# A change to a kernel

A Trainium2 kernel in raw Bass. Each change is traced through the code before it is run; then its result is given, and at the end why.

## The inputs

From the reference program:

~~~python
D_MODEL = 1024
BATCH = 1
SEQ = 2048
DEPTH = 1
CHUNK = 64
WINDOW = 128
WINDOW_CHUNKS = WINDOW // CHUNK
N_Q_HEADS = 8
N_KV_HEADS = 2
Q_PER_KV = N_Q_HEADS // N_KV_HEADS
HEAD_DIM = 64
ATTN_WIDTH = N_Q_HEADS * HEAD_DIM
KV_WIDTH = N_KV_HEADS * HEAD_DIM
SSM_WIDTH = D_MODEL // 2
SSM_GROUP = 16
SSM_GROUPS = SSM_WIDTH // SSM_GROUP
SSM_STATE = 64
DT_MIN = 1e-3
DT_MAX = 1e-1
N_BRANCHES = 2
IN_WIDTH = ATTN_WIDTH + 2 * KV_WIDTH + SSM_WIDTH + N_BRANCHES * D_MODEL
D_FF = 2816
CONV_WIDTH = 3
REL_BUCKETS = 32
REL_MAX_DIST = 128
RMS_EPS = 1e-6
NEG_INF = -1e30
kernel_name = "hybrid_swa_sink_s5_convffn_block"
~~~

The reference program's inputs, by name, type and shape:

~~~text
x: float32 [1, 2048, 1024]
w_in: float32 [1, 1024, 3328]
attn_sinks: float32 [1, 8]
w_attn_branch: float32 [1, 512, 1024]
lam_re: float32 [1, 32, 64]
lam_im: float32 [1, 32, 64]
log_dt: float32 [1, 32]
ssm_b_re: float32 [1, 32, 64, 16]
ssm_b_im: float32 [1, 32, 64, 16]
ssm_c_re: float32 [1, 32, 16, 64]
ssm_c_im: float32 [1, 32, 16, 64]
ssm_d: float32 [1, 512]
w_glu: float32 [1, 512, 512]
b_glu: float32 [1, 512]
w_ssm_branch: float32 [1, 512, 1024]
w_out: float32 [1, 1024, 1024]
rel_bias: float32 [32, 8]
norm_mix: float32 [1, 1024]
norm_ffn: float32 [1, 1024]
w_up: float32 [1, 1024, 5632]
conv_w: float32 [1, 3, 5632]
conv_b: float32 [1, 5632]
w_down: float32 [1, 2816, 1024]
norm_final: float32 [1024]
~~~

## The kernel

This version passes the check below. Parts that the changes do not touch are left out, as marked.

~~~python
from contextlib import ExitStack
import numpy as np
import concourse.bass as bass
from concourse import mybir
F32 = mybir.dt.float32
F32R = mybir.dt.float32r
I32 = mybir.dt.int32
BF16 = mybir.dt.bfloat16
ALU = mybir.AluOpType
ACT = mybir.ActivationFunctionType
AX = mybir.AxisListType
P = 128
SEQ, D = 2048, 1024
T = 1024
BLOCKS = SEQ // T
HALF = 512
TT = T // P
KD = D // P
HD, QH = 64, 8
CH = 64
SW, SG, SC, SS = 512, 32, 16, 64
STEP = 8
PAIRS = SG // 2
# ... lines 24 to 27 left out
NREL = 3 * CH - 1
EPS = 1e-6
MASKED = -1e30
N_IN, N_GATE, N_GLU, N_AB, N_OUT = 10, 2 * KD, 2, KD, KD
# ... lines 32 to 38 left out
U_TABLES = 12
# ... lines 40 to 46 left out
TB_W, TB_C, TB_T, TB_V, TB_N = 0, 256, 512, 768, 1280
# ... lines 48 to 56 left out
def shape_constants():
    rel = np.arange(NREL) - (2 * CH - 1)
    onehot = (rel_bucket(rel)[None, :] == np.arange(32)[:, None]).astype(np.float32)
    eye = np.eye(P, dtype=np.float32)
    return onehot, eye
def build(nc, A):
    with ExitStack() as ctx:
        base_t = ctx.enter_context(nc.sbuf_tensor("arena", [P, ARENA // 4], F32))
        base = nc.sbuf_base - ARENA
        assert base >= 0 and base_t is not None
        def at(name, kib, shape, dt=F32):
            return nc.alloc_sbuf_tensor_at(name, [P] + shape, dt, offset=base + int(kib * K))
        def sem(name):
            return ctx.enter_context(nc.semaphore(name))
        def wait(eng, s, v):
            if not isinstance(v, int) or v > 0:
                eng.wait_ge(s, v)
        act_hi = at("act_hi", 0, [KD, T], F32R)
        act_lo = at("act_lo", 32, [KD, T], F32R)
        attn_hi = at("attn_hi", 64, [4, T], F32R)
        attn_lo = at("attn_lo", 80, [4, T], F32R)
        xres = at("xres", 64, [TT, D])
        xin = at("xin", 96, [TT, D])
        uT = at("uT", 96, [4, T])
        logit = [at(f"logit{i}", 112 + 4 * i, [8, P]) for i in range(2)]
        probT = [at(f"probT{i}", 120 + 4 * i, [8, P]) for i in range(2)]
        ytok = at("ytok", 112, [STEP, SW])
        ybr_hi = at("ybr_hi", 96, [4, T], F32R)
        ybr_lo = at("ybr_lo", 112, [4, T], F32R)
        qT = at("qT", 128, [T // CH, 4, CH])
# ... lines 87 to 93 stand in the diff
        s_rot = [at(f"s_rot{i}", s5s[i] + 1, [2, P]) for i in range(3)]
        s_tmp = [at(f"s_tmp{i}", s5s[i] + 2, [2, P]) for i in range(3)]
        s_scan = [at(f"s_scan{i}", s5s[i] + 3, [2, P]) for i in range(3)]
# ... lines 97 to 102 left out
        yT_hi = at("yT_hi", 144, [4, T], F32R)
        yT_lo = at("yT_lo", 160, [4, T], F32R)
        glu_s = [at(f"glu_s{i}", 128 + 2 * i, [HALF]) for i in range(2)]
        glu_y = [at(f"glu_y{i}", 132 + 2 * i, [HALF]) for i in range(2)]
        sig = [at(f"sig{i}", a, [T]) for i, a in enumerate((136, 140, 128, 132))]
# ... lines 108 to 122 left out
        pre = [at(f"pre{i}", 80 + 4.5 * i, [T + 2]) for i in range(2)]
        zc = [[at(f"z{n}{i}", 64 + 8 * n + 4 * i, [T]) for i in range(2)] for n in range(2)]
# ... lines 125 to 133 left out
        def keep(name, shape, dt=F32):
# ... lines 135 to 137 left out
            assert kept[0] * K <= ARENA
            return t
        ident = keep("ident", [P])
        kprev = keep("kprev", [CH])
        vprev = keep("vprev", [P])
        halo = keep("halo", [FT, 2, 2])
        convp = keep("convp", [FT, 2, 4])
# ... lines 145 to 148 left out
        gain = keep("gain", [KD])
        bglu = keep("bglu", [4])
        sink = keep("sink", [2, 2, 2])
        stat_x, stat_f, stat_o = ({n: keep(f"{n}_{which}", [TT]) for n in ("ssq", "var", "std", "rstd", "nt1", "nt2")}
# ... lines 153 to 162 left out
        ps = ctx.enter_context(nc.psum_tensor("ps", [P, 8, HALF], F32))
        raw_in = [sem(f"raw_loaded{i}") for i in range(2)]
        raw_free = [sem(f"raw_free{i}") for i in range(2)]
        hi_made = sem("w_hi_made")
# ... lines 167 to 172 stand in the diff
        set_evac = sem("setup_evacuated")
        s5_in = sem("s5_inputs_loaded")
        set_zero = sem("tables_zeroed")
        bias_st = sem("bias_table_stored")
# ... lines 177 to 185 left out
        sq_x, sq_f, sq_o = sem("x_squares_summed"), sem("ffn_squares_summed"), sem("out_squares_summed")
        var_x, var_f, var_o = sem("x_variance_ready"), sem("ffn_variance_ready"), sem("out_variance_ready")
        std_x, std_f, std_o = sem("x_std_ready"), sem("ffn_std_ready"), sem("out_std_ready")
# ... lines 189 to 192 left out
        proj_done = sem("projection_first_half_done")
        proj_evac = sem("projection_half_out")
# ... lines 195 to 264 left out
        chain_v = sem("dve_order")
# ... lines 266 to 298 left out
        def out_parts(blk):
            return 1 + sum(len(tail_parts(b)) for b in range(blk)) + blk
        FFN_PARTS = [(0, 4), (4, 6), (6, 7), (7, 8)]
# ... lines 302 to 313 left out
        def x_half(blk, h):
            return xnext[:, :, :] if blk and h == 0 else xin[:, 4 * h:4 * h + 4, :]
        class Order:
# ... lines 317 to 321 left out
            def settle(self, eng):
                eng.wait_ge(self.sem, self.n if self.reg is None else self.reg * self.per + self.n)
            def link(self, eng, ins):
                self.mark(ins)
                self.settle(eng)
            def enter(self, reg, per):
                self.reg, self.per, self.start = reg, per, self.n
            def leave(self, iters):
                assert self.n - self.start == self.per, (self.n - self.start, self.per)
# ... lines 331 to 338 left out
        def bc(ap, shape):
            return ap.to_broadcast(shape)
        def place(first, *named):
            out = []
            for name, shape in named:
                out.append(at("set_" + name, first, shape))
                first += (int(np.prod(shape)) * 4 + 31) // 32 * 32 / K
            return out
        per, vec, powers = [PAIRS], [PAIRS, SC], [PAIRS, STEP + 1]
        tcs, = place(64, ("tcs", [PAIRS, 2, NCH]))
# ... lines 349 to 355 stand in the diff
            152.5, ("pwr", powers), ("pwi", powers), ("rvr", [PAIRS, STEP]), ("rvi", [PAIRS, STEP]),
            ("lamr", per), ("lami", per), ("ldt", per))
        short = ("dt", "lrdt", "mag", "th", "k", "r", "half", "sh", "abr", "abi", "nr", "den", "rden", "cfr", "cfi", "e")
        sm = dict(zip(short, place(155, *((n, per) for n in short))))
        e2 = at("set_e2", 156, per, I32)
        long_ = ("sn", "cs", "t1", "t2", "q1r", "q1i", "q2r", "q2i")
        sm.update(zip(long_, place(157, *((n, per) for n in long_))))
        dskip, = place(157.5, ("dskip", [SG, SC]))
        cpi, = place(160, ("cpi", [PAIRS, STEP + 1, SC]))
# ... lines 365 to 377 stand in the diff
        def _(sp):
            def load(n, b, unit):
                wait(sp, raw_free[b], n)
                src = A["wu"][bass.ds(unit, 1)].rearrange("u p n -> (u p) n")
                sp.dma_start(w_raw[b][:, :], src).then_inc(raw_in[b], 16)
            def store_state_output():
                sp.wait_ge(set_dve, 5)
                for g in range(2):
                    rows = slice(SS * g, SS * g + SS)
                    for ri, cp in enumerate((cpr, cpi)):
                        lo = TB_V + ri * 256 + g * P
                        sp.dma_start(A["tables"][:, rows, lo:lo + P].rearrange("g p n -> p g n"),
                                      cp[rows, :, 1:, :].rearrange("p a t c -> p a (t c)")).then_inc(v_st, 16)
            def store_first_order():
                sp.wait_ge(set_dve, 6)
                sp.wait_ge(set_zero, 16 * 5)
                for g in range(2):
                    for s in range(STEP):
                        lo = TB_T + g * P + s * SC
                        sp.dma_start(A["tables"][:, s * SC:(s + 1) * SC, lo:TB_T + g * P + P].rearrange("g p n -> p g n"),
                                      kmat[0:SC, :, g, 0:P - s * SC]).then_inc(set_out, 16)
            def load_pair(i, c):
                for n in range(2):
                    src = A["wu"][bass.ds(i * 4 + (U_UP + 2 * c + n), 1)].rearrange("u p n -> (u p) n")
                    sp.dma_start(pair_raw[c % 2][n][:, :, :].rearrange("p k n -> p (k n)"), src).then_inc(pair_in[c % 2], 16)
            def store_ff(blk, i, c):
                sp.wait_ge(ff_done, i * 2 + (blk * FT + c + 1))
                dst = A["ff"][bass.ds(i * 2 + c, 1)].rearrange("u p t -> (u p) t")
                sp.dma_start(dst, zc[0][c % 2][:, :]).then_inc(ff_st[c % 2], 16)
            def load_down(blk, i, c, k0):
                sp.wait_ge(raw_free[c % 2], i * 2 + (blk * (UNITS // 2) + U_FFN // 2 + c // 2))
                src = A["wu"][bass.ds(i * 4 + (U_DN + c - k0), 1)].rearrange("u p n -> (u p) n")
                sp.dma_start(w_raw[c % 2][:, :], src).then_inc(raw_in[c % 2], 16)
            def load_ff(blk, i, c, p):
                if not isinstance(i, int) or c >= 4:
                    sp.wait_ge(ff_ready, i * 4 + (blk * ITEMS + c - 3))
                src = A["ff"][bass.ds(i * 4 + (c - p * FT), 1)].rearrange("u p t -> (u p) t")[:, p * HALF:(p + 1) * HALF]
                sp.dma_start(ff_raw[c % 4], src).then_inc(ffr_in[c % 4], 16)
            def ffn_traffic(blk):
                x2 = A["x2"].rearrange("(n p) d -> p n d", p=P)
# ... lines 418 to 449 left out
                for k in range(4, 8):
# ... lines 451 to 454 left out
                    if k == 7:
# ... lines 456 to 460 left out
                        if blk + 1 < BLOCKS:
                            load_x(sp, blk + 1)
# ... lines 463 to 469 left out
                with sp.Fori(6, 11) as i:
                    for c in range(4):
                        load_down(blk, i, c, FT)
# ... lines 473 to 483 stand in the diff
                    for g in range(2):
                        rows = slice(SS * g, SS * g + SS)
                        for ri in range(2):
# ... lines 487 to 493 stand in the diff
                    store_first_order()
                first = U_TABLES // 2 + 1 if blk == 0 else 0
                with sp.Fori(first, U_FFN // 2) as i:
                    for b in range(2):
                        load(i + blk * (UNITS // 2), b, i * 2 + b)
                ffn_traffic(blk)
            sp.wait_ge(set_zero, 16 * 5)
            sp.wait_ge(bias_st, 16)
# ... lines 502 to 505 left out
        def _(pool):
# ... lines 507 to 510 left out
            def split(n_slot, n_all, b, hi, lo):
                pool.wait_ge(raw_in[b], n_slot * 16 + 16)
                pool.sem_inc(apart, 1)
                nc.gpsimd.tensor_copy(hi, w_raw[b][:, :]).then_inc(hi_made, 1)
                pool.wait_ge(hi_made, n_all + 1)
                nc.gpsimd.tensor_tensor(lo, w_raw[b][:, :], f(hi), ALU.subtract).then_inc(w_ready, 1)
# ... lines 517 to 522 left out
            for blk in range(BLOCKS):
# ... lines 524 to 539 left out
                def half(j, i, c):
# ... lines 541 to 559 left out
                half(W12, 0, 1)
                def period(i, c):
                    here = isinstance(i, int)
                    if not here or c:
                        half(W22, i, c)
                    if not here or c + 1 < FT:
                        half(S1, i, c + 1)
                        half(S2, i, c + 1)
                    if not here or c + 2 < FT:
                        half(W11, i, c + 2)
                        half(W12, i, c + 2)
                    if not here or c + 1 < FT:
                        half(S3, i, c + 1)
                        half(S4, i, c + 1)
# ... lines 574 to 594 left out
        def _(act):
            order = Order(chain_a)
            def copy(out, in_, s=None, n=1, **kw):
                ins = nc.scalar.activation(out, in_, kw.pop("func", ACT.Identity), **kw)
# ... lines 599 to 623 stand in the diff
                act.wait_ge(set_zero, 16 * 5)
                for hp in range(2):
                    src = heads[hp][:, CH - 1:CH - 1 + CH * (NREL - 1)].rearrange("g (q r) -> q g r", q=CH)
                    rows = slice(CH * hp, CH * hp + CH)
                    act.dma_start(bias[rows, 2, :, :], src[:, :, 0:2 * CH]).then_inc(bias_in, 16)
                    act.dma_start(bias[rows, 1, :, 0:CH], src[:, :, CH:2 * CH]).then_inc(bias_in, 16)
                    act.dma_start(bias[rows, 1, :, CH:], src[:, :, 0:CH]).then_inc(bias_in, 16)
                    if blk == 0:
                        act.dma_start(bias[rows, 0, :, 0:CH], src[:, :, CH:2 * CH]).then_inc(bias_in, 16)
            def store_phases():
                act.wait_ge(set_dve, 3)
                act.dma_start(A["tables"][:, :, TB_C:TB_T].rearrange("g p n -> p g n"),
                              tcs[:, :, :, :].rearrange("p a b n -> p a (b n)")).then_inc(set_out, 16)
            def state_input():
                act.wait_ge(set_out, 16)
                for j in range(8):
                    act.wait_ge(set_pe, 1 + j + 1)
                    copy(wt[:, 2 * j:2 * j + 2].rearrange("p a b n -> p (a b n)"), ps[:, 2 + j % 4, :], set_evac, 1)
                act.wait_ge(set_evac, 9)
                act.dma_start(A["tables"][:, :, TB_W:TB_C].rearrange("g p n -> p g n"),
                              wt[:, :, :, :].rearrange("p a b n -> p a (b n)")).then_inc(set_out, 16)
            def first_order():
                for j in range(4):
                    act.wait_ge(set_pe, 9 + j + 1)
                    for g in range(2):
                        copy(kmat[0:SC, 4 * j:4 * j + 4, g, :], ps[0:SC, 4 + 2 * (j % 2) + g, :].rearrange("p (a n) -> p a n", a=4),
                             set_evac if g else None)
            def square(src, stat, i, sq, count):
                wait(act, sq, count - 1)
                nc.scalar.activation(junk[i % 2][:, :].bitcast(BF16), src, ACT.Square,
                                     accum_out=stat["ssq"][:, i:i + 1]).then_inc(sq, 1)
            def root(stat, var, std, count, lo, hi):
                act.wait_ge(var, count)
                copy(stat["std"][:, lo:hi], stat["var"][:, lo:hi], std, 1, func=ACT.Sqrt)
            def transposed_hi(blk, h):
                for n in range(8 * h, 8 * h + 8):
# ... lines 660 to 669 stand in the diff
                act.wait_ge(dn_evac, blk * TT + i + 1)
                square(xres[:, i, :], stat_o, i, sq_o, blk * TT + i)
            def store_out(blk, i):
                act.wait_ge(o_ready, blk * TT + i + 1)
# ... lines 674 to 687 stand in the diff
                    dst = (qT[:, 8 * h:8 * h + 8, u, :] if u < 4 else kT[:, CH + h * HALF:CH + (h + 1) * HALF] if u == 4
                           else vT[:, cols] if u == 5 else uT[:, u - 6, cols])
                    act.wait_ge(*((s_used, blk * U_OUT + proj_unit(n) + 1) if h else (proj_done, blk * N_IN + u + 1)))
                    src = ps[:, h, :].rearrange("p (a q) -> p a q", q=CH) if u < 4 else ps[:, h, :]
                    copy(dst, src, proj_evac, 1)
# ... lines 693 to 704 stand in the diff
                        load_bias(blk)
                        if blk == 0:
                            store_phases()
                gates = A["gates"]
# ... lines 709 to 711 left out
                def gate_out(n):
# ... lines 713 to 715 left out
                    copy(stage[h][:, :], ps[:, h, :], gate_evac, 1)
# ... lines 717 to 723 left out
                def sigmoid(t):
                    act.wait_ge(sig_in[t % 4], 16 * (blk * 4 + t // 4 + 1))
                    copy(sig[t % 4][:, :], sig[t % 4][:, :], sig_ready, 1, func=ACT.Sigmoid)
# ... lines 727 to 735 stand in the diff
                    act.wait_ge(vtr_done, blk * 2 + j + 1)
                    src = ps[:, 6 + j, :].rearrange("p (t n) -> p t n", t=4)
                    copy(v_odd[:, 4 * j:4 * j + 4, :], src)
                    copy(v_even[0:CH, 4 * j:4 * j + 4, :], src[0:CH])
                    order.mark(copy(v_even[CH:, 4 * j + 1:4 * j + 5, :], src[CH:]))
                order.settle(act)
                copy(kprev[:, :], kT[:, T:T + CH])
                copy(vprev[CH:, :], v_even[CH:, TT, :], kv_ready, 1)
                for n in range(15 if blk == 0 else 12, 20):
                    proj_out(n)
                if blk == 0:
                    first_order()
                def attn_out_hi(i):
# ... lines 749 to 754 left out
                    copy(attn_hi[:, :, i * P:(i + 1) * P].rearrange("p j (a q) -> p j a q", a=2), src, ah_done, 1)
                def load_rec(n):
                    act.dma_start(tbl_r[n % NR][:, :], A["tables"][n][:, 0:N_REC]).then_inc(rec_in[n % NR], 16)
                def load_outp(n):
                    act.dma_start(tbl_o[n % NO][:, :], A["tables"][n][:, TB_T:]).then_inc(outp_in[n % NO], 16)
                def steps_out(lo, hi):
                    for s in range(lo, hi):
                        act.wait_ge(utr_done, blk * STEP + s + 1)
                        copy(ustep[:, :, s, :], ps[:, 4 + s % 2, :].rearrange("p (g c) -> p g c", g=SG), ustep_ready, 1)
                for i in range(TT + 2):
                    if 1 <= i <= TT:
# ... lines 766 to 771 left out
                        copy(esk[b][:, :], dif[b][:, :], exp_done, 1, func=ACT.Exp)
# ... lines 773 to 853 left out
                act.dma_start(gffn[:, :], bc(A["norm_ffn"], [P, D])).then_inc(gffn_in, 16)
                def ffn_root(p):
                    lo, hi = FFN_PARTS[p]
# ... lines 857 to 962 left out
                act.dma_start(gfin[:, :], bc(A["norm_final"], [P, D])).then_inc(gfin_in, 16)
                with act.Fori(1, 4) as i:
                    for c in range(4):
                        down_hi(i, c)
# ... lines 967 to 973 stand in the diff
                down_hi(0, 23)
                out_square(blk, 3)
                down_hi(0, 24)
                down_hi(0, 25)
                root(stat_o, var_o, std_o, out_parts(blk), 0, 4)
# ... lines 979 to 985 left out
                if blk + 1 == BLOCKS:
                    for i in range(4, TT):
                        out_square(blk, i)
                        root(stat_o, var_o, std_o, out_parts(blk) + i - 3, i, i + 1)
# ... lines 990 to 993 left out
        def _(dve):
            v = nc.vector
            order = Order(chain_v)
            def link(ins):
                order.link(dve, ins)
# ... lines 999 to 1005 stand in the diff
                x = sm["t2"][:, :]
                link(ts(k, x, 1.4426950408889634, MAGIC, ALU.mult, ALU.add))
# ... lines 1008 to 1016 left out
            def norm_scale(stat, lo, hi, sq, sq_count, var, std, part):
                c = slice(lo, hi)
# ... lines 1019 to 1029 left out
            def transposed_lo(blk, h):
                for n in range(8 * h, 8 * h + 8):
                    k = n % 8
                    cols = slice(h * HALF, (h + 1) * HALF)
                    dve.wait_ge(hi_done, blk * 24 + n + 1)
                    stt(act_lo[:, k, cols], ps[:, 4 + n % 4, :], gain[:, k:k + 1], f(act_hi[:, k, cols]),
                        ALU.mult, ALU.subtract).then_inc(act_ready, 1)
            def out_root(blk, lo, hi, part):
                norm_scale(stat_o, lo, hi, sq_o, blk * TT + hi, var_o, std_o, part)
                if lo == 0:
                    dve.wait_ge(gfin_in, 16 * (blk + 1))
            def out_scaled(i):
                stt(xres[:, i, :], xres[:, i, :], stat_o["rstd"][:, i:i + 1], gfin[:, :], ALU.mult, ALU.mult).then_inc(o_ready, 1)
            def out_norm(blk, lo, hi, part):
                out_root(blk, lo, hi, part)
                for i in range(lo, hi):
                    out_scaled(i)
            def norm_x(blk, h):
                norm_scale(stat_x, 4 * h, 4 * h + 4, sq_x, blk * TT + 4 * h + 4, var_x, std_x, 2 * blk + h + 1)
                for i in range(4 * h, 4 * h + 4):
# ... lines 1050 to 1056 stand in the diff
            link(ts(s["k"], s["th"], 1.0 / (2 * np.pi), MAGIC, ALU.mult, ALU.add))
            link(ts(s["k"], s["k"], -MAGIC, None, ALU.add))
            c1 = 6.28125
            c2 = float(np.float32(np.round((2 * np.pi - c1) * 2 ** 20) / 2 ** 20))
            c3 = float(2 * np.pi - c1 - c2)
            link(stt(s["r"], s["k"], -c1, s["th"], ALU.mult, ALU.add))
            link(stt(s["r"], s["k"], -c2, s["r"], ALU.mult, ALU.add))
            link(stt(s["r"], s["k"], -c3, s["r"], ALU.mult, ALU.add))
# ... lines 1065 to 1071 stand in the diff
            link(tt(s["abr"], s["mag"], s["cs"], ALU.mult))
            link(tt(s["abi"], s["mag"], s["sn"], ALU.mult))
            link(ts(s["nr"], s["abr"], -1.0, None, ALU.add))
            link(tt(s["t1"], lamr[:, :], lamr[:, :], ALU.mult))
            link(tt(s["t2"], lami[:, :], lami[:, :], ALU.mult))
# ... lines 1077 to 1085 left out
                    link(stt(outi, t1, -1.0, t2, ALU.mult, ALU.subtract))
                else:
                    link(tt(outi, t1, t2, ALU.subtract if conj else ALU.add))
# ... lines 1089 to 1097 stand in the diff
            src = (s["cs"], s["sn"])
            for j in range(3):
                dst = (s["q1r"], s["q1i"]) if j % 2 == 0 else (s["q2r"], s["q2i"])
# ... lines 1101 to 1106 left out
            while n < NCH:
# ... lines 1108 to 1110 left out
                cmul(tcs[:, :, 0, n:2 * n], tcs[:, :, 1, n:2 * n], tcs[:, :, 0, 0:n], tcs[:, :, 1, 0:n],
                     bc(tcs[:, :, 0, n - 1:n], wn), bc(tcs[:, :, 1, n - 1:n], wn), ta, tb)
                n *= 2
            dve.sem_inc(set_dve, 1)
            w3 = [P, PAIRS, SC]
            ta3 = t_a[:, 0:PAIRS * SC].rearrange("p (a c) -> p a c", a=PAIRS)
            tb3 = t_b[:, 0:PAIRS * SC].rearrange("p (a c) -> p a c", a=PAIRS)
            cmul(bbr[:, :, :], bbi[:, :, :], bc(sm["cfr"][:, :].unsqueeze(2), w3), bc(sm["cfi"][:, :].unsqueeze(2), w3),
                 bre[:, :, :], bim[:, :, :], ta3, tb3)
            link(v.memset(pwr[:, :, 0], 1.0))
            link(v.memset(pwi[:, :, 0], 0.0))
            for t in range(1, STEP + 1):
                cmul(pwr[:, :, t], pwi[:, :, t], pwr[:, :, t - 1], pwi[:, :, t - 1], s["abr"], s["abi"], s["t1"], s["t2"])
            for t in range(STEP):
                link(v.tensor_copy(rvr[:, :, t], pwr[:, :, STEP - 1 - t]))
                link(v.tensor_copy(rvi[:, :, t], pwi[:, :, STEP - 1 - t]))
            def outer(outr, outi, pr, pi, xr, xi, n, negate):
                w4 = [P, PAIRS, n, SC]
                ta = t_a[:, 0:PAIRS * n * SC].rearrange("p (a t c) -> p a t c", a=PAIRS, t=n)
                tb = t_b[:, 0:PAIRS * n * SC].rearrange("p (a t c) -> p a t c", a=PAIRS, t=n)
                pr4, pi4 = (bc(q.unsqueeze(3), w4) for q in (pr, pi))
                xr4, xi4 = (bc(q.unsqueeze(2), w4) for q in (xr, xi))
                cmul(outr, outi, pr4, pi4, xr4, xi4, ta, tb, negate=negate)
            outer(wsr[:, :, :, :], wsi[:, :, :, :], rvr[:, :, :], rvi[:, :, :], bbr[:, :, :], bbi[:, :, :], STEP, False)
            dve.sem_inc(set_dve, 1)
            link(v.tensor_copy(cpr[:, :, 0, :], cre[:, :, :]))
            link(ts(cpi[:, :, 0, :], cim[:, :, :], -1.0, None, ALU.mult))
            outer(cpr[:, :, 1:, :], cpi[:, :, 1:, :], pwr[:, :, 1:], pwi[:, :, 1:], cre[:, :, :], cim[:, :, :], STEP, True)
            dve.sem_inc(set_dve, 1)
            dg = dskip[0:SC, :, :]
            link(tt(dg, dg, bc(ident[0:SC, 0:SC].unsqueeze(1), [SC, SG, SC]), ALU.mult))
            dve.wait_ge(set_evac, 13)
            km = kmat[0:SC, :, :, 0:SC].rearrange("p a g c -> p (a g) c")
            v.tensor_tensor(km, km, dg, ALU.add).then_inc(set_dve, 1)
            for blk in range(BLOCKS):
# ... lines 1146 to 1234 left out
                for n in range(8):
# ... lines 1236 to 1238 left out
                    tt(yT_lo[:, kt, :].rearrange("p (n t) -> p t n", t=STEP)[sel], ps[:, 2 + n % 6, :].rearrange("p (t n) -> p t n", t=4),
                       f(yT_hi[:, kt, :]).rearrange("p (n t) -> p t n", t=STEP)[sel], ALU.subtract).then_inc(y_ready, 1)
# ... lines 1241 to 1307 left out
                def ffn_scaled(p):
                    lo, hi = FFN_PARTS[p]
# ... lines 1310 to 1312 left out
                    if hi < TT:
                        dve.wait_ge(x2_st, 16 * (blk * TT + hi))
# ... lines 1315 to 1354 left out
                def conv_row(i, c):
                    v.tensor_copy(conv_v[c % 2][:, :], convp[:, bass.ds(i * 2 + c, 1)].rearrange("p a u c -> p (a u c)")).then_inc(row_v, 1)
                def near(n, i, c):
# ... lines 1358 to 1360 left out
                    stt(z, pre[n][:, 1:T + 1], conv_v[c % 2][:, 4 * n + 1:4 * n + 2], z, ALU.mult, ALU.add).then_inc(near_done, 1)
                def far(n, i, c):
                    dve.wait_ge(near_done, conv_no(n, blk, i, c))
                    z = zc[n][c % 2][:, :]
                    stt(z, pre[n][:, 0:T], conv_v[c % 2][:, 4 * n:4 * n + 1], z, ALU.mult, ALU.add).then_inc(far_done, 1)
# ... lines 1366 to 1480 left out
                for k in range(16, 23):
                    down_low(0, k)
                    if blk + 1 < BLOCKS and k in (16, 18):
                        norm_x(blk + 1, k // 2 - 8)
# ... lines 1485 to 1490 left out
                out_root(blk, 0, 4, out_parts(blk))
# ... lines 1492 to 1500 left out
                for i in range(4, TT):
                    down_add(i)
                    if blk + 1 == BLOCKS and i > 4:
                        out_norm(blk, i - 1, i, out_parts(blk) + i - 4)
                if blk + 1 == BLOCKS:
                    out_norm(blk, TT - 1, TT, out_parts(blk) + 4)
# ... lines 1507 to 1514 stand in the diff
                for j in range(8):
                    if j >= 4:
                        pe.wait_ge(set_evac, 1 + j - 3)
                    for q in range(4):
                        w = (wsr, wsi)[q % 2][:, 2 * j + q // 2].rearrange("p t c -> p (t c)")
                        ins = nc.tensor.transpose(ps[:, 2 + j % 4, q * P:(q + 1) * P], w, ident[:, :])
                    ins.then_inc(set_pe, 1)
                pe.wait_ge(set_evac, 9)
            def s5_first_order():
                pe.wait_ge(set_dve, 5)
                pe.wait_ge(kv_ready, 1)
                for j in range(4):
                    if j >= 2:
                        pe.wait_ge(set_evac, 9 + j - 1)
                    for g in range(2):
                        rows = slice(SS * g, SS * g + SS)
                        for q in range(4):
                            p = 4 * j + q
                            o = ps[0:SC, 4 + 2 * (j % 2) + g, q * P:(q + 1) * P]
                            mm(o, bbr[rows, p, :], cpr[rows, p, 0:STEP, :].rearrange("p t c -> p (t c)"), start=True, stop=False)
                            ins = mm(o, bbi[rows, p, :], cpi[rows, p, 0:STEP, :].rearrange("p t c -> p (t c)"), start=False, stop=True)
                    ins.then_inc(set_pe, 1)
                pe.wait_ge(set_evac, 13)
            def transposes(blk, h):
                for n in range(8 * h, 8 * h + 8):
# ... lines 1540 to 1546 left out
                    for q in range(4):
                        src = x_half(blk, h)[:, q, k * P:(k + 1) * P]
                        ins = nc.tensor.transpose(ps[:, 4 + n % 4, q * P:(q + 1) * P], src, ident[:, :])
                    ins.then_inc(tr_done, 1)
            def operands(blk, lo, hi):
                for m in range(lo, hi):
# ... lines 1553 to 1561 left out
                    for q in range(4):
# ... lines 1563 to 1567 left out
                        ins = nc.tensor.transpose(ps[:, operand_bank(m), q * P:(q + 1) * P], src, ident[:, :])
                    ins.then_inc(ftr_done, 1)
            def unit_half(bank, b, h, srcs_hi, srcs_lo, k0=0, kn=KD):
                cols = slice(h * HALF, (h + 1) * HALF)
                for k in range(kn):
                    ins = three(ps[:, bank, :], w_hi[b][:, k0 + k, :], w_lo[b][:, k0 + k, :], srcs_hi[:, k, cols], srcs_lo[:, k, cols],
                                k == 0, k == kn - 1)
# ... lines 1575 to 1587 stand in the diff
                    ins.then_inc(s_used if h else proj_done, 1)
                def gate(n):
                    u, h = n // 2, n % 2
                    if h == 0:
                        pe.wait_ge(w_ready, w0 + gate_unit(u) + 1)
                    if n < 2:
                        pe.wait_ge(proj_evac, blk * 2 * N_IN + 11 + n)
                    elif n < 4:
                        pe.wait_ge(proj_evac, (blk + 1) * 2 * N_IN - 3 + n)
                    else:
# ... lines 1598 to 1606 stand in the diff
                pe.wait_ge(proj_evac, blk * 2 * N_IN + 12)
                for j in range(2):
                    for q in range(4):
                        i = 4 * j + q
                        ins = nc.tensor.transpose(ps[:, 6 + j, q * P:(q + 1) * P], vT[:, i * P:(i + 1) * P], ident[:, :])
                    ins.then_inc(vtr_done, 1)
                def qk(i):
                    if i >= 1:
                        pe.wait_ge(logits_read, blk * TT + i)
                    now, before = CH + i * P, i * P
                    for pr in range(2):
                        for par in range(2):
                            for g in range(2):
                                rows = slice(CH * g, CH * g + CH)
                                lhs = qT[rows, 2 * i + par, 2 * pr:2 * pr + 2, :].rearrange("p a q -> p (a q)")
                                c = par * 256 + pr * P
                                if par:
                                    ins = mm(ps[:, 4 + g, c:c + P], lhs, kT[rows, now:now + P], start=True, stop=True)
                                else:
                                    mm(ps[:, 4 + g, c:c + CH], lhs, kT[rows, now:now + CH], start=True, stop=True)
                                    ins = mm(ps[:, 4 + g, c + CH:c + P], lhs, kT[rows, before:before + CH], start=True, stop=True)
                    ins.then_inc(qk_done, 1)
                def p_transposes(i):
# ... lines 1630 to 1632 left out
                    for j in range(8):
                        ins = nc.tensor.transpose(ps[:, 6 + j // 4, (j % 4) * P:(j % 4 + 1) * P], logit[i % 2][:, j, :], ident[:, :])
                    ins.then_inc(tp_done, 1)
                def pv(i):
# ... lines 1637 to 1639 left out
                    for par in range(2):
                        for g in range(2):
                            vv = (v_even, v_odd)[par][:, i, CH * g:CH * g + CH]
                            rhs = probT[i % 2][:, 4 * g + 2 * par:4 * g + 2 * par + 2, :].rearrange("p a n -> p (a n)")
                            ins = mm(ps[CH * g:CH * g + CH, 2 + i % 2, par * 256:(par + 1) * 256], vv, rhs, start=True, stop=True)
# ... lines 1645 to 1654 stand in the diff
                for i in range(TT + 2):
                    if i < TT:
                        qk(i)
# ... lines 1658 to 1662 left out
                    if i == TT:
                        pe.wait_ge(proj_evac, (blk + 1) * 2 * N_IN)
                        pe.wait_ge(logits_read, (blk + 1) * TT)
                    if i >= TT:
                        for s in range((i - TT) * 4, (i - TT) * 4 + 4):
                            if s >= 2:
                                pe.wait_ge(ustep_ready, blk * STEP + s - 1)
                            for q in range(4):
                                src = uT[:, q, :].rearrange("p (n t) -> p t n", t=STEP)[:, s, :]
                                ins = nc.tensor.transpose(ps[:, 4 + s % 2, q * P:(q + 1) * P], src, ident[:, :])
                            ins.then_inc(utr_done, 1)
                pe.wait_ge(ustep_ready, (blk + 1) * STEP)
                pe.wait_ge(attn_ready, (blk + 1) * TT)
                for n in range(PAIRS + 3):
                    if n < PAIRS:
                        if n >= 2:
                            pe.wait_ge(st_ready, blk * PAIRS + n - 1)
                        for g in range(2):
                            src = ustep[:, 2 * n + g].rearrange("p t c -> p (t c)")
                            ins = nc.tensor.transpose(ps[:, 2 + n % 2, g * P:(g + 1) * P], src, ident[:, :])
                        ins.then_inc(st_done, 1)
                    if 1 <= n <= PAIRS:
# ... lines 1685 to 1690 left out
                        for ri in range(2):
                            for g in range(2):
                                ins = mm(ps[SS * g:SS * g + SS, s_bank[m % 2], ri * P:(ri + 1) * P],
# ... lines 1694 to 1843 left out
                def down_bank(c, bank, first, last):
                    q, half = bank // 2, bank % 2
                    tok, cols = slice(q * P, (q + 1) * P), slice(half * HALF, (half + 1) * HALF)
                    hi, lo = wd[c % 4]
# ... lines 1848 to 1897 left out
INPUTS = ["x", "wu", "rel_bias", "sinks", "lam_re", "lam_im", "log_dt", "b_re", "b_im", "c_re", "c_im", "ssm_d",
          "norm_mix", "norm_ffn", "norm_final", "b_glu", "conv", "onehot", "eye"]
def lay_out(x, w_in, attn_sinks, w_attn_branch, lam_re, lam_im, log_dt, ssm_b_re, ssm_b_im, ssm_c_re, ssm_c_im,
# ... lines 1901 to 1926 left out
    conv = np.concatenate([np.asarray(conv_w)[0], np.asarray(conv_b)], axis=0)
    conv = conv.reshape(4, 2, FT, P).transpose(3, 2, 1, 0)
    sinks = np.repeat(np.asarray(attn_sinks)[0].reshape(4, 2).transpose(1, 0), HD, axis=0)
    onehot, eye = shape_constants()
# ... lines 1931 to 1942 left out
def program(nc, arrays):
    A = {n: nc.dram_tensor(f"in_{n}", list(arrays[n].shape), F32, kind="ExternalInput").ap() for n in INPUTS}
    A["out"] = nc.dram_tensor("out_0", [SEQ, D], F32, kind="ExternalOutput").ap()
    A["tables"] = nc.dram_tensor("tables", [PAIRS, P, TB_N], F32, kind="Internal").ap()
    A["gates"] = nc.dram_tensor("gates", [N_GATE, P, T], F32, kind="Internal").ap()
    A["ff"] = nc.dram_tensor("ff", [FT, P, T], F32, kind="Internal").ap()
    A["x2"] = nc.dram_tensor("x2", [T, D], F32, kind="Internal").ap()
    A["bias_scr"] = nc.dram_tensor("bias_scr", [QH, CH, NREL], F32, kind="Internal").ap()
# ... lines 1951 to 1959 left out
~~~

## The check

Each version is built for the chip and then run in the instruction-level simulator with its race detector on. The run must end, and the outputs must be finite and agree with the reference within bounds. A version can fail by a data race, a semaphore race, a deadlock, NaN or inf, wrong values, a read of memory that it has not written, or a refusal by the build. The simulator fills memory that was never written with NaN and refuses most reads of bytes that still belong to an earlier tile.

## Change 1, to the kernel above

~~~diff
--- before.py
+++ after.py
@@ -87,7 +87,7 @@
         kT = at("kT", 144, [CH + T])
         v_odd = at("v_odd", 148.5, [TT, P])
         v_even = at("v_even", 152.5, [TT + 1, P])
-        vT = at("vT", 112, [T])
+        vT = at("vT", 96, [T])
         ustep = at("ustep", 128, [SG, STEP, SC])
         s5s = [144, 152, 96]
         ssT = [at(f"ssT{i}", s5s[i], [2, P]) for i in range(3)]
@@ -167,6 +167,7 @@
         w_ready = sem("w_ready")
         s_used = sem("s_units_used")
         set_in = sem("setup_loaded")
+        ident_in = sem("identity_and_gain_loaded")
         set_dve = sem("setup_dve")
         set_act = sem("setup_act")
         set_pe = sem("setup_pe")
@@ -349,7 +350,7 @@
         wt, = place(64, ("wt", [PAIRS, 2, P]))
         t_a, t_b = place(80, ("t_a", [PAIRS * STEP * SC]), ("t_b", [PAIRS * STEP * SC]))
         kmat, = place(80, ("kmat", [PAIRS, 2, P]))
-        wsr, wsi = place(96, ("wsr", [PAIRS, STEP, SC]), ("wsi", [PAIRS, STEP, SC]))
+        wsr, wsi = place(100, ("wsr", [PAIRS, STEP, SC]), ("wsi", [PAIRS, STEP, SC]))
         cpr, bbr, bbi = place(116, ("cpr", [PAIRS, STEP + 1, SC]), ("bbr", vec), ("bbi", vec))
         bre, bim, cre, cim = place(148.5, ("bre", vec), ("bim", vec), ("cre", vec), ("cim", vec))
         pwr, pwi, rvr, rvi, lamr, lami, ldt = place(
@@ -365,13 +366,21 @@
         onehot, relb = place(169, ("onehot", [NREL]), ("relb", [QH]))
         natb, = place(170, ("natb", [NREL]))
         zeros, = place(172, ("zeros", [256]))
-        N_SET_IN = 11
+        N_SET_IN = 9
         N_S5_IN = 7
         N_SET_OUT = 1 + 2 * STEP + 1
         block = ctx.enter_context(nc.Block())
         xs = A["x"].rearrange("(n p) d -> p n d", p=P)
-        def load_x(eng, blk):
-            for j in range(4):
+        s5_loads = [(lamr[:, :], A["lam_re"]), (lami[:, :], A["lam_im"]), (ldt[:, :], A["log_dt"]),
+                    (bre[:, :, :], A["b_re"]), (bim[:, :, :], A["b_im"]), (cre[:, :, :], A["c_re"]), (cim[:, :, :], A["c_im"])]
+        loads = [(onehot[0:32, :], A["onehot"]), (relb[0:32, :], A["rel_bias"]),
+                 (dskip[0:SC, :, :], A["ssm_d"]),
+                 (bglu[:, :], A["b_glu"]), (convp[:, :, :, :], A["conv"]), (sink[:, 0, 0, :], A["sinks"][:, 0:2]),
+                 (sink[:, 0, 1, :], A["sinks"][:, 0:2]), (sink[:, 1, 0, :], A["sinks"][:, 2:4]),
+                 (sink[:, 1, 1, :], A["sinks"][:, 2:4])]
+        assert len(s5_loads) == N_S5_IN and len(loads) == N_SET_IN
+        def load_x(eng, blk, lo=0, hi=4):
+            for j in range(lo, hi):
                 eng.dma_start(x_half(blk, j // 2)[:, 2 * (j % 2):2 * (j % 2) + 2, :],
                               xs[:, blk * TT + 2 * j:blk * TT + 2 * j + 2, :]).then_inc(x_in[j], 16)
         @block.sync
@@ -473,11 +482,14 @@
                         load_ff(blk, i, c, 1)
             for blk in range(BLOCKS):
                 if blk == 0:
-                    sp.wait_ge(s5_in, 16 * N_S5_IN)
-                    sp.wait_ge(set_in, 16 * N_SET_IN)
-                    load_x(sp, 0)
+                    load_x(sp, 0, 0, 2)
                     load(0, 0, 0)
+                    load_x(sp, 0, 2, 4)
                     load(0, 1, 1)
+                    for o, i in loads:
+                        sp.dma_start(o, i).then_inc(set_in, 16)
+                    load(1, 0, 2)
+                    load(1, 1, 3)
                     sp.wait_ge(set_dve, 1)
                     sp.dma_start(A["tables"][:, :, TB_T:TB_V].rearrange("g p n -> p g n"),
                                  bc(zeros[:, :].unsqueeze(1), [P, PAIRS, 256])).then_inc(set_zero, 16)
@@ -487,7 +499,7 @@
                             lo = TB_V + ri * 256 + (1 - g) * P
                             sp.dma_start(A["tables"][:, rows, lo:lo + P].rearrange("g p n -> p g n"),
                                          bc(zeros[rows, 0:P].unsqueeze(1), [SS, PAIRS, P])).then_inc(set_zero, 16)
-                    for n in range(2, U_TABLES + 2):
+                    for n in range(4, U_TABLES + 2):
                         load(n // 2, n % 2, n)
                         if n == U_TABLES - 1:
                             store_state_output()
@@ -599,25 +611,18 @@
                 if s is not None:
                     ins.then_inc(s, n)
                 return ins
-            s5_loads = [(lamr[:, :], A["lam_re"]), (lami[:, :], A["lam_im"]), (ldt[:, :], A["log_dt"]),
-                        (bre[:, :, :], A["b_re"]), (bim[:, :, :], A["b_im"]), (cre[:, :, :], A["c_re"]), (cim[:, :, :], A["c_im"])]
-            loads = [(ident[:, :], A["eye"]), (onehot[0:32, :], A["onehot"]), (relb[0:32, :], A["rel_bias"]),
-                     (dskip[0:SC, :, :], A["ssm_d"]), (gain[:, :], A["norm_mix"]),
-                     (bglu[:, :], A["b_glu"]), (convp[:, :, :, :], A["conv"]), (sink[:, 0, 0, :], A["sinks"][:, 0:2]),
-                     (sink[:, 0, 1, :], A["sinks"][:, 0:2]), (sink[:, 1, 0, :], A["sinks"][:, 2:4]),
-                     (sink[:, 1, 1, :], A["sinks"][:, 2:4])]
+            act.dma_start(ident[:, :], A["eye"]).then_inc(ident_in, 16)
+            act.dma_start(gain[:, :], A["norm_mix"]).then_inc(ident_in, 16)
             for o, i in s5_loads:
                 act.dma_start(o, i).then_inc(s5_in, 16)
-            for o, i in loads:
-                act.dma_start(o, i).then_inc(set_in, 16)
-            assert len(s5_loads) == N_S5_IN and len(loads) == N_SET_IN
-            act.wait_ge(set_pe, 1)
-            copy(natb[0:QH, :], ps[0:QH, 3, 0:NREL], set_evac, 1)
-            act.wait_ge(set_evac, 1)
-            act.dma_start(A["bias_scr"], bc(natb[0:QH, :].unsqueeze(1), [QH, CH, NREL])).then_inc(bias_st, 16)
-            act.wait_ge(set_dve, 2)
-            copy(sm["sn"][:, :], sm["r"][:, :], func=ACT.Sin)
-            copy(sm["sh"][:, :], sm["half"][:, :], set_act, 1, func=ACT.Sin)
+            def bias_and_angles():
+                act.wait_ge(set_pe, 1)
+                copy(natb[0:QH, :], ps[0:QH, 3, 0:NREL], set_evac, 1)
+                act.wait_ge(set_evac, 1)
+                act.dma_start(A["bias_scr"], bc(natb[0:QH, :].unsqueeze(1), [QH, CH, NREL])).then_inc(bias_st, 16)
+                act.wait_ge(set_dve, 2)
+                copy(sm["sn"][:, :], sm["r"][:, :], func=ACT.Sin)
+                copy(sm["sh"][:, :], sm["half"][:, :], set_act, 1, func=ACT.Sin)
             def load_bias(blk):
                 heads = A["bias_scr"].rearrange("(g h) q r -> h g (q r)", h=2)
                 act.wait_ge(bias_st, 16)
@@ -660,10 +665,10 @@
                     k = n % 8
                     act.wait_ge(tr_done, blk * 16 + n + 1)
                     copy(act_hi[:, k, h * HALF:(h + 1) * HALF], ps[:, 4 + n % 4, :], hi_done, 1, scale=gain[:, k:k + 1])
-            def x_squares(blk, h):
-                for i in range(4 * h, 4 * h + 4):
+            def x_squares(blk, lo, hi):
+                for i in range(lo, hi):
                     act.wait_ge(x_in[i // 2], 16 * (blk + 1))
-                    square(x_half(blk, h)[:, i % 4, :], stat_x, i, sq_x, blk * TT + i)
+                    square(x_half(blk, i // 4)[:, i % 4, :], stat_x, i, sq_x, blk * TT + i)
             def x_root(blk, h):
                 root(stat_x, var_x, std_x, 2 * blk + h + 1, 4 * h, 4 * h + 4)
             def out_square(blk, i):
@@ -674,14 +679,15 @@
                 act.dma_start(A["out"].rearrange("(n p) d -> n p d", p=P)[blk * TT + i], xres[:, i, :]).then_inc(out_st, 16)
             for blk in range(BLOCKS):
                 if blk == 0:
-                    x_squares(blk, 0)
+                    x_squares(blk, 0, 4)
                     x_root(blk, 0)
-                    x_squares(blk, 1)
+                    x_squares(blk, 4, 6)
+                    act.wait_ge(ident_in, 16 * 2)
                     transposed_hi(blk, 0)
+                    x_squares(blk, 6, 8)
                     x_root(blk, 1)
                 else:
                     transposed_hi(blk, 0)
-                transposed_hi(blk, 1)
                 def proj_out(n):
                     u, h = n // 2, n % 2
                     cols = slice(h * HALF, (h + 1) * HALF)
@@ -693,12 +699,16 @@
                 if blk == 0:
                     act.wait_ge(chain_p, 3)
                 copy(kT[:, 0:CH], kprev[:, :])
-                for n in range(12):
+                for n in (0, 2, 1) + tuple(range(3, 12)):
                     proj_out(n)
-                    if blk and n == 0:
-                        for i in range(4, TT):
-                            out_square(blk - 1, i)
-                        root(stat_o, var_o, std_o, out_parts(blk - 1) + 1, 4, 8)
+                    if n == 0:
+                        transposed_hi(blk, 1)
+                        if blk:
+                            for i in range(4, TT):
+                                out_square(blk - 1, i)
+                            root(stat_o, var_o, std_o, out_parts(blk - 1) + 1, 4, 8)
+                        else:
+                            bias_and_angles()
                     if blk and 4 <= n < TT:
                         store_out(blk - 1, n)
                     if n == 7:
@@ -727,9 +737,10 @@
                 gate_out(0)
                 gate_out(1)
                 if blk == 0:
+                    proj_out(12)
+                    proj_out(13)
                     state_input()
-                    for n in range(12, 15):
-                        proj_out(n)
+                    proj_out(14)
                     act.wait_ge(set_dve, 5)
                 copy(v_even[CH:, 0, :], vprev[CH:, :])
                 for j in range(2):
@@ -967,7 +978,7 @@
                 for k in range(16, 23):
                     down_hi(0, k)
                     if blk + 1 < BLOCKS and k in (16, 18):
-                        x_squares(blk + 1, k // 2 - 8)
+                        x_squares(blk + 1, 2 * k - 32, 2 * k - 28)
                         x_root(blk + 1, k // 2 - 8)
                 for i in range(3):
                     out_square(blk, i)
@@ -999,7 +1010,6 @@
             tt, ts, stt = v.tensor_tensor, v.tensor_scalar, v.scalar_tensor_tensor
             MAGIC = 12582912.0
             v.memset(zeros[:, :], 0.0).then_inc(set_dve, 1)
-            dve.wait_ge(s5_in, 16 * N_S5_IN)
             def exp_of(out, x):
                 k, r, e = sm["k"][:, :], sm["t1"][:, :], sm["e"][:, :]
                 link(ts(sm["t2"][:, :], x, -87.0, 88.0, ALU.max, ALU.min))
@@ -1050,7 +1060,13 @@
                     x = x_half(blk, h)[:, i % 4, :]
                     ts(x, x, stat_x["rstd"][:, i:i + 1], None, ALU.mult).then_inc(xn_ready, 1)
             s = {n: t[:, :] for n, t in sm.items()}
+            norm_x(0, 0)
+            dve.wait_ge(ident_in, 16 * 2)
+            transposed_lo(0, 0)
+            norm_x(0, 1)
+            dve.wait_ge(s5_in, 16 * N_S5_IN)
             exp_of(s["dt"], ldt[:, :])
+            transposed_lo(0, 1)
             link(tt(s["lrdt"], lamr[:, :], s["dt"], ALU.mult))
             exp_of(s["mag"], s["lrdt"])
             link(tt(s["th"], lami[:, :], s["dt"], ALU.mult))
@@ -1065,7 +1081,6 @@
             link(ts(s["r"], s["r"], -3.1415925, 3.1415925, ALU.max, ALU.min))
             v.tensor_scalar(s["half"], s["r"], 0.5, None, ALU.mult).then_inc(set_dve, 1)
             dve.wait_ge(set_in, 16 * N_SET_IN)
-            norm_x(0, 0)
             dve.wait_ge(set_act, 1)
             link(tt(s["cs"], s["sh"], s["sh"], ALU.mult))
             link(ts(s["cs"], s["cs"], -2.0, 1.0, ALU.mult, ALU.add))
@@ -1089,9 +1104,6 @@
             cmul(s["cfr"], s["cfi"], lamr[:, :], lami[:, :], s["nr"], s["abi"], s["t1"], s["t2"], conj=True)
             link(tt(s["cfr"], s["cfr"], s["rden"], ALU.mult))
             link(tt(s["cfi"], s["cfi"], s["rden"], ALU.mult))
-            transposed_lo(0, 0)
-            norm_x(0, 1)
-            transposed_lo(0, 1)
             link(tt(s["t1"], s["mag"], s["mag"], ALU.mult))
             link(tt(s["t1"], s["t1"], s["t1"], ALU.mult))
             link(tt(rho[:, :], s["t1"], s["t1"], ALU.mult))
@@ -1507,8 +1519,6 @@
         @block.tensor
         def _(pe):
             mm = nc.tensor.matmul
-            pe.wait_ge(set_in, 16 * N_SET_IN)
-            mm(ps[0:QH, 3, 0:NREL], relb[0:32, :], onehot[0:32, :], start=True, stop=True).then_inc(set_pe, 1)
             def s5_state_input():
                 pe.wait_ge(set_dve, 4)
                 pe.wait_ge(set_evac, 1)
@@ -1575,13 +1585,15 @@
                 return ins
             for blk in range(BLOCKS):
                 w0 = blk * UNITS
+                if blk == 0:
+                    pe.wait_ge(ident_in, 16 * 2)
                 transposes(blk, 0)
                 def proj(n):
                     u, h = n // 2, n % 2
                     if h == 0:
                         pe.wait_ge(w_ready, w0 + proj_unit(n) + 1)
                     if n >= 2:
-                        pe.wait_ge(proj_evac, blk * 2 * N_IN + n - 1)
+                        pe.wait_ge(proj_evac, blk * 2 * N_IN + (3 if n == 3 else n - 1))
                     if n in (12, 13):
                         pe.wait_ge(gate_evac, blk * GATES + n - 11)
                     ins = unit_half(h, proj_unit(n) % 2, h, act_hi, act_lo)
@@ -1598,9 +1610,12 @@
                         pe.wait_ge(gate_evac, blk * GATES + n - 1)
                     ins = unit_half(h, gate_unit(u) % 2, h, act_hi, act_lo)
                     ins.then_inc(s_used if h else gate_done, 1)
-                for n in range(12):
+                for n in (0, 2, 1) + tuple(range(3, 12)):
                     if n == 1:
                         transposes(blk, 1)
+                        if blk == 0:
+                            pe.wait_ge(set_in, 16 * N_SET_IN)
+                            mm(ps[0:QH, 3, 0:NREL], relb[0:32, :], onehot[0:32, :], start=True, stop=True).then_inc(set_pe, 1)
                     if n < 2:
                         pe.wait_ge(act_ready, blk * 24 + 8 * n + 8)
                     proj(n)
@@ -1645,10 +1660,10 @@
                     ins.then_inc(pv_done, 1)
                 gate(0)
                 gate(1)
-                if blk == 0:
-                    s5_state_input()
                 for n in range(12, 20):
                     proj(n)
+                    if blk == 0 and n == 13:
+                        s5_state_input()
                 if blk == 0:
                     s5_first_order()
                 pe.wait_ge(kv_ready, blk + 1)
~~~

### Trace

1. The diff in order.
 - `vT` moves 112→96 KiB.
 - New semaphore `ident_in`.
 - `wsr, wsi` move 96→100 KiB.
 - `N_SET_IN` goes 11→9. The load lists are hoisted and `load_x` takes a range.
 - SP drops its `s5_in`/`set_in` waits, issues x, weights and the `set_in` loads, and puts units 2 and 3 before the zero stores.
 - ACT loads `ident` and `gain` under `ident_in`, and the bias and sine work becomes `bias_and_angles`.
 - `x_squares` takes a range.
 - ACT moves `transposed_hi(blk, 1)` behind `proj_out(0)` and uses order 0, 2, 1, 3.
 - `proj_out(12)` and `proj_out(13)` precede `state_input`.
 - DVE does the block 0 norms first and `transposed_lo(0, 1)` after the first exponential.
 - PE moves the bias matmul (bank 3), reorders `proj`, changes one `proj_evac` count, and puts `s5_state_input` after `proj(13)`.

2. `vT` covers [1024] fp32 = 4 KiB, so 96–100, the bytes of `uT[:,0]`. Does `proj_out(12)` overwrite `vT` before its transposes read it? On PE the `vT` transposes come before `gate(0)` and `proj(12)`. ACT waits for `proj_done` 7, which `proj(12)` raises. The Trainium skill's TensorE page says matmuls complete in program order, so the transposes have read `vT`. In block 1 ACT copies V out before its n = 12. Closed in both blocks.

3. `wsr` and `wsi` are 16·8·16·4 = 8192 bytes each, so 100–108 and 108–116. `cpr` begins at 116, with no overlap. `xin` half 1 is 112–128, so do `wsi` or `cpr` overwrite live x? DVE writes them after `transposed_lo(0, 1)`, whose `hi_done` 16 follows `tr_done` 16, and so the last x transpose. Squares 6 and 7 are behind `norm_x(0, 1)`, which takes `sq_x` 8. ACT's outputs 10 to 13 write only 96–100, below `wsr`. Output 14 writes `uT[:,1]` at 100–104 after `state_input`, which waits for `set_pe` 9, when all reads of `wsr` and `wsi` are over.

4. Loads. `s5_loads` has 7 entries and `loads` has 9, matching the constants. `ident_in` gets 2·16, and PE, ACT and DVE each wait for 32 before the first use of `ident` or `gain`. Who guards `bglu`, `convp` and `sink`? DVE keeps its `set_in` wait of 144. PE waits 144 before the bias matmul, and ACT takes `set_pe` 1 from that matmul. x lands at 96–128 and the s5 vectors at 148.5 and up, so overlapping DMAs write different bytes. The address of `junk` is left out, and so is its relation to `onehot`.

5. Bank use under order 0, 2, 1, 3, block 0. `proj(0)` writes bank 0. `proj(2)` writes bank 0 after `proj_evac` 1, the copy of 0. `proj(1)` writes bank 1. `proj(3)` writes bank 1 after 3, and the third copy is output 1. `proj(4)` waits 3, while bank 0 was emptied by copy 2. `proj(5)` waits 4, the copy of 3. From there the order is sequential: `proj(11)` waits 10. In block 1 every number shifts by 20, both branches included.

6. Completion counts. `proj(0)` and `proj(2)` raise `proj_done` to 1 and 2, and ACT's outputs 0 and 2 wait for those. `proj(1)` and `proj(3)` raise `s_used` in unit order. `proj(2)` reads only half 0 of the activations, covered by `act_ready` 8. It needs weight unit 1, in the other slot; unit 0 stays in its slot until `proj(1)`, because `s_used` rises only there.

7. Is there a cycle at the start?
 - ACT: squares 0–3, root, squares 4–5, `transposed_hi(0, 0)`, squares 6–7, root.
 - DVE: `norm_x(0, 0)`, `transposed_lo(0, 0)`, `norm_x(0, 1)`. Each takes what ACT has just issued.
 - PE transposes of half 0 feed both. `act_ready` 8 starts `proj(0)`, ACT empties it, and `proj(2)` and the half 1 transposes go on.
 - DVE takes `s5_in` 112, whose DMAs were issued at the start, then joins `transposed_lo(0, 1)`.
 - PE issues the bias matmul, giving `set_pe` 1. ACT finishes `transposed_hi(0, 1)`, copies bank 3, and waits for `set_dve` 2.
 - DVE reaches `half` without needing more from ACT, then waits for `set_act` 1, which the two sines raise.
 No cycle appears. ACT's `chain_p` 3 wait now comes earlier; the pool lines are left out.

8. SP. `load(1, 0, 2)` and `load(1, 1, 3)` wait for one `raw_free` each, from the splits of units 0 and 1, which go into slots with no earlier user. The zero stores come before `load(2, 0, 4)`, so nothing there needs `s_used`. ACT's `load_bias` at n = 7 waits for `set_zero` 80, already issued by then. The loop from 4 continues the same slot numbers.

9. State input. PE runs `proj(12)` after `proj_evac` 11 and `gate_evac` 1, then `proj(13)`, then transposes into banks 2–5. ACT does outputs 12 and 13 and enters `state_input`, raising `set_evac` from 1 to 9. PE j = 4 needs 2 and the last, j = 7, needs 5; the tail needs 9. `proj(14)` needs `proj_evac` 13, already reached. ACT then does output 14 and waits for `set_dve` 5, which DVE reaches without PE. Banks 6 and 7 hold V meanwhile and are untouched. Banks 4 and 5 were read by ACT and DVE before `set_dve` 4.

10. Block 1. `kT[:, 0:CH]` at 144 is now copied before the half 1 transposes are read out. Is an older reader left? `transposed_hi(1, 0)` has seen `tr_done` 24, so PE is past block 0's down matmuls and the half 0 transposes. `out_square` for 4–7 still follows both `transposed_hi` halves, so its place against DVE is kept. `vT` at 96 is written at n = 10, after `store_out(7)` took `o_ready` 8, so DVE has finished block 0's output. `x_squares(1, ...)` gives 0–4 at k = 16 and 4–8 at k = 18, with `i // 4` choosing the half.

11. DVE chain. `transposed_lo(0, 1)` after `exp_of(s["dt"], ...)` touches none of the `sm` scratch, and the exponential's steps are linked. `s` is defined before its uses, and `norm_x` uses its own statistics.

12. Weighing. The riskiest new access is ACT writing `uT[:,0]` over `vT` before `state_input`; PE order plus the `proj_done` 7 wait closes it, and the 100 KiB start keeps `wsr` clear. The swapped projection order is matched by the count 3 at n = 3. What remains rests on left-out lines (`junk`, pool start). The forecast is a pass.

Verdict before the run: it passes the check (chance of passing: 84 in 100).

### Result

The version passed the check. It also gave the right result on a Trainium2 chip.

## Why change 1 passed

A near version failed with a data race:

~~~text
RaceCondition: Single-core race (core 0)
WRITE(uT_55) without proper synchronization with prior op WRITE(set_wsr_231) which is DVE instruction #243, but this WRITE is only synchronized with DVE instructions through #168.
Prior Instruction I-4811 : DVE TensorTensor wait:S[dve_order]>=216 out=[dt.float32@set_wsr_231_set:[[2048, 128], [1, 2048]]] in=[dt.float32@set_t_a_228_set:[[2048, 128], [1, 2048]], dt.float32@set_t_b_229_set:[[2048, 128], [1, 2048]]] op=AluOpType.subtract  update:S[dve_order]++1
[cut]
~~~

From that version to this one:

~~~diff
--- before.py
+++ after.py
@@ -88,5 +88,5 @@
         v_odd = at("v_odd", 148.5, [TT, P])
         v_even = at("v_even", 152.5, [TT + 1, P])
-        vT = at("vT", 112, [T])
+        vT = at("vT", 96, [T])
         ustep = at("ustep", 128, [SG, STEP, SC])
         s5s = [144, 152, 96]
@@ -351,5 +351,5 @@
         t_a, t_b = place(80, ("t_a", [PAIRS * STEP * SC]), ("t_b", [PAIRS * STEP * SC]))
         kmat, = place(80, ("kmat", [PAIRS, 2, P]))
-        wsr, wsi = place(96, ("wsr", [PAIRS, STEP, SC]), ("wsi", [PAIRS, STEP, SC]))
+        wsr, wsi = place(100, ("wsr", [PAIRS, STEP, SC]), ("wsi", [PAIRS, STEP, SC]))
         cpr, bbr, bbi = place(116, ("cpr", [PAIRS, STEP + 1, SC]), ("bbr", vec), ("bbi", vec))
         bre, bim, cre, cim = place(148.5, ("bre", vec), ("bim", vec), ("cre", vec), ("cim", vec))
~~~

The tightest place is ACT's reorder: `proj_out(12)` and `proj_out(13)` now run before `state_input()`. They write `uT[:, 0]`, 96 to 100 KiB. Before state input, nothing orders those writes after DVE's writes of `wsr` and `wsi`, nor after PE's transposes of them.

The line that keeps it right is `wsr, wsi = place(100, ...)`. Each table is 16·8·16·4 = 8192 bytes, so the pair fills 100 to 116 KiB, clear of `uT[:, 0]` and ending where `cpr` starts. The near version placed them at 96. Its message names exactly that pair: the `uT_55` write is ordered only through DVE #168, while the `set_wsr_231` write is #243. The deciding rule, from the message, is that overlapping writes on two engines need a synchronization path.

The `vT` line is the other half. At 112 it would lie under `wsi` (108 to 116), so it moves to 96. There it shares bytes with `uT[:, 0]`, but PE transposes `vT` before `proj(12)`, and ACT waits on that matmul's `proj_done`. Matmuls complete in program order, as the Trainium skill's TensorE page states.

The next overlap, `proj_out(14)` at 100 to 104, follows `state_input()`, whose last copy waits for `set_pe` 9. In the passing kernel before the change, all of outputs 12 to 14 came after `state_input()`, which protected `wsr` at 96.

The trace in hindsight. The forecast was right. Step 3 decided it: the tables at 100 to 116 KiB, outputs 10 to 13 confined to 96 to 100, and output 14 held behind `set_pe` 9. Step 2 closed the other new overlap, `vT` with `uT[:, 0]`. The copy order 0, 2, 1, 3 with its count of 3, the `set_evac` counts 2, 5 and 9, and the load counts 9 and 7 all recount. Steps 4, 6, 7 and 8 leaned on left-out lines: `junk`, the pool queue's splits and `chain_p`. The run found no race or deadlock there in the simulator, and the chip gave the right result.

To carry over. When a copy is moved ahead of a phase whose waits used to cover it, compare the bytes it writes with every buffer that phase's engines still write or read. If a buffer is moved to clear them, check what lies at its new end too.
